# Two-layer trunk: attention, retention, gated feed-forward, spatial gating, final norm

A Trainium2 kernel in Tile, and a series of changes to it. Each change is traced through the code, then its result is given.

The matrix products of `up`, `down` and `v_unit` use a seven-product block scheme, in `down` with an eighth slot group, and each of their fp32 operands is split into a high and a low `F32R` part that TensorE multiplies in three passes (`mm3`). Every stage after `Heads` is a list of `Slot` objects, and `run` writes loads and preps ahead of the matmuls within the limits `N_RAW` and `N_SPLIT`. Raw rows arrive by DMA in `rp`, sums live in `sc`, split pieces and the norm gain in `sp`, large operands in the one-slot `q` tags, the residual in `h0` to `h3`, and products in PSUM banks `b0` to `b7`. Norms, transposes and final rows are hung on slots as `pre` hooks. Dependences follow the order in which the code writes its accesses, and a new tile of a tag waits until an earlier tile's last access frees a slot.

## The inputs

The reference program's inputs, by name, type and shape:

~~~text
x: float32 [1, 1024, 1024]
attn_norm_g: float32 [2, 1024]
ffn_norm_g: float32 [2, 1024]
ab_w_in: float32 [1, 1024, 4608]
ab_w_out: float32 [1, 1536, 1024]
ab_rel_bias: float32 [1, 8, 257]
c_w_in: float32 [1, 1024, 4096]
c_ln_g: float32 [1, 2048]
c_ln_b: float32 [1, 2048]
c_w_s: float32 [1, 8, 128, 128]
c_b_s: float32 [1, 8, 128]
c_w_out: float32 [1, 2048, 1024]
ffn_w_up: float32 [2, 1024, 5632]
ffn_conv_w: float32 [2, 3, 5632]
ffn_conv_b: float32 [2, 5632]
ffn_w_down: float32 [2, 2816, 1024]
final_norm_g: float32 [1024]
~~~

## The kernel

This version passes the check below. Parts that the changes do not touch are left out, as marked.

~~~python
import math
from contextlib import ExitStack
import concourse.bass as bass
import concourse.tile as tile
from concourse import mybir
from concourse.masks import make_identity
from concourse._compat import with_exitstack
F32 = mybir.dt.float32
F32R = mybir.dt.float32r
AF = mybir.ActivationFunctionType
ALU = mybir.AluOpType
PSUM = bass.MemoryType.PSUM
P = 128
T = 1024
NT = T // P
D = 1024
KT = D // P
EPS = 1e-6
NEG = -1e30
RH = 4
NF = 22
NG = 8
UNIT = 2048
GAMMA = [1.0 - 2.0 ** (-5 - h) for h in range(RH)]
class Slot:
    def __init__(self, loads, prep, mm, post=None, pieces=1):
        self.loads, self.prep, self.mm, self.post, self.pieces = loads, prep, mm, post, pieces
        self.pre = []
N_RAW, N_SPLIT, N_FILL = 7, 6, 2
class Stage2:
    def __init__(self, ctx, tc, ident, neghalf, small, dram, gains, const):
        self.tc, self.nc = tc, tc.nc
        self.ident, self.neghalf, self.small, self.dram, self.gains = ident, neghalf, small, dram, gains
        self.const = const
        def pool(name, bufs=1, **kw):
            return ctx.enter_context(tc.tile_pool(name=name, bufs=bufs, reuse_waits="tile", **kw))
        self.qp, self.hp, self.xp = pool("q"), pool("h"), pool("x")
        self.rp, self.scp, self.spp = pool("rp", N_RAW), pool("sc", 5), pool("sp", N_SPLIT)
        self.ps = pool("ps2", space=PSUM)
        self.raw_live = 0
    def q(self, i, name, dt=F32R):
        return self.qp.tile([P, 4, 512], dt, tag=f"q{i}", name=name)
    def hx(self, i, name):
        if i == 4:
            return self.xp.tile([P, 2, D], F32, tag="x", name=name)
        return self.hp.tile([P, 2, D], F32, tag=f"h{i}", name=name)
    def bank(self, i, name):
        return self.ps.tile([P, 512], F32, tag=f"b{i}", name=name)
    def load(self, src, name):
        self.raw_live += 1
        t = self.rp.tile([P, src.shape[-1]], F32, tag="rp", name=name)
        self.nc.sync.dma_start(t, src)
        return t
    def free(self, n=1):
        self.raw_live -= n
    def sum_(self, a, b, op, name, out=None):
        t = self.scp.tile([P, 512], F32, tag="sc", name=name) if out is None else out
        self.nc.vector.tensor_tensor(t, a, b, op)
        return t
    def split(self, src, name):
        s = self.spp.tile([P, 2, 512], F32R, tag="sp", name=name)
        self.nc.scalar.activation(s[:, 0, :], src, AF.Copy)
        self.nc.vector.tensor_tensor(s[:, 1, :], src, s[:, 0, :].bitcast(F32), ALU.subtract)
        return s
    def mm3(self, o, lh, ll, rh, rl, first, last):
        mm = self.nc.tensor.matmul
        mm(o, lh, rh, start=first, stop=False, skip_group_check=True)
        mm(o, lh, rl, start=False, stop=False, skip_group_check=True)
        mm(o, ll, rh, start=False, stop=last, skip_group_check=True)
    def acc(self, dst, src):
        self.nc.vector.tensor_tensor(dst, dst, src, ALU.add)
    def copy(self, dst, src):
        self.nc.scalar.activation(dst, src, AF.Copy)
    def run(self, slots):
        nl = np_ = held = 0
        for i, s in enumerate(slots):
            while True:
                if np_ < len(slots) and (np_ <= i or held + slots[np_].pieces <= N_SPLIT):
                    while nl <= np_:
                        slots[nl].loads()
                        nl += 1
                    slots[np_].prep()
                    held += slots[np_].pieces
                    np_ += 1
                elif nl < len(slots) and self.raw_live + 2 <= N_RAW:
                    slots[nl].loads()
                    nl += 1
                else:
                    break
            for f in s.pre:
                f()
            s.mm()
            held -= s.pieces
            if s.post is not None:
                s.post()
    BLOCKS = {"B11": (4, 5), "B21": (6, 12), "B22": (13, 7), "T1": (10, 11), "T2": (3, 8), "T3": (9, 0), "T4": (1, 2)}
    def begin_norm(self, n, h, spill):
        self.nn, self.h, self.spill = n, h, spill
        self.gb = self.spp.tile([P, D], F32, tag="sp", name=f"gain{n}")
        self.nc.gpsimd.dma_start(self.gb, self.gains[n].partition_broadcast(P))
        self.hn, self.B = {}, {}
    def block(self, key):
        if key not in self.B:
            self.B[key] = [self.q(i, f"{key}_{self.nn}_{j}") for j, i in enumerate(self.BLOCKS[key])]
        return self.B[key]
    def rstd(self, src, mul, add, name):
        v = self.small.tile([P, 1], F32, tag="var", name=f"var_{name}")
        r = self.small.tile([P, 1], F32, tag="rstd", name=f"rstd_{name}")
        self.nc.vector.tensor_scalar(v, src, mul, add, ALU.mult, ALU.add)
        self.nc.gpsimd.tensor_tensor(r, v, self.neghalf, ALU.pow)
        return r
    def norm_rows(self, src, dst, name):
        ss = self.small.tile([P, 1], F32, tag="ss", name=f"ss_{name}")
        self.nc.scalar.activation(dst, src, AF.Square, accum_out=ss)
        r = self.rstd(ss, 1.0 / D, EPS, name)
        self.nc.vector.scalar_tensor_tensor(dst, src, r, self.gb, ALU.mult, ALU.mult)
    def rows(self, tt):
        a, b = divmod(tt, 2)
        if b == 0:
            self.hn[a] = self.hx(4, f"hn{self.nn}_{a}")
        self.norm_rows(self.h[a][:, b, :], self.hn[a][:, b, :], f"n{self.nn}_{tt}")
        if self.spill is not None:
            self.nc.gpsimd.dma_start(self.spill[tt], self.h[a][:, b, :])
    def cols(self, tt):
        a, b = divmod(tt, 2)
        hn = self.hn[a][:, b, :]
        x = self.h[a][:, b, :].rearrange("p (k t) -> p k t", k=KT)
        for hf in range(2):
            p = self.bank(2 + hf, f"nt{self.nn}_{tt}_{hf}")
            for k in range(4):
                self.nc.tensor.transpose(p[:, k * P:(k + 1) * P], hn[:, (hf * 4 + k) * P:(hf * 4 + k + 1) * P],
                                         self.ident)
            pv = p.rearrange("p (k t) -> p k t", k=4)
            key = ("B11", "B21")[hf] if tt >= 4 else (None, "B22")[hf]
            if key is not None:
                hi, lo = self.block(key)
                c = slice(tt % 4 * P, tt % 4 * P + P)
                self.copy(hi[:, :, c], pv)
                self.nc.vector.tensor_tensor(lo[:, :, c], pv, hi[:, :, c].bitcast(F32), ALU.subtract)
            self.copy(x[:, hf * 4:hf * 4 + 4, :], pv)
    def sums(self, key, j):
        v = [t.rearrange("p b (k t) -> p b k t", k=KT) for t in (self.h[2 + j], self.h[j])]
        x11, x21, x12, x22 = v[0][:, :, 0:4], v[0][:, :, 4:8], v[1][:, :, 0:4], v[1][:, :, 4:8]
        out, a, b = {"T1": (x11, x12, x11), "T2": (x11, x22, x11), "T3": (x12, x22, x12), "T4": (x21, x21, x11)}[key]
        hi, lo = self.block(key)
        for c in range(2):
            o = out[:, c]
            self.nc.vector.tensor_tensor(o, a[:, c], b[:, c], ALU.subtract)
            t = slice((2 * j + c) * P, (2 * j + c + 1) * P)
            self.copy(hi[:, :, t], o)
            self.nc.vector.tensor_tensor(lo[:, :, t], o, hi[:, :, t].bitcast(F32), ALU.subtract)
    def down(self, tag, pairs, y, w, h_src):
        n_p = len(pairs)
        st = {}
        h = [None] * 4
        def res(base, name):
            return [self.q(i, f"{tag}{name}{k}", F32) for k, i in enumerate(base[:-(-n_p // 4)])]
        def at(tiles, n):
            return tiles[n // 4][:, n % 4, :]
        def ysrc(n, i, j):
            return y(pairs[n][j - 1], i - 1)
        def wsrc(n, i, j):
            f = pairs[n][i - 1]
            return w[f][:, (j - 1) * 512:j * 512]
        h_at = [1 + a * (n_p - 2) // 4 for a in range(4)]
        def load_h(a):
            h[a] = self.hx(a, f"{tag}h{a}")
            self.nc.sync.dma_start(h[a], h_src[2 * a:2 * a + 2].rearrange("t p d -> p t d"))
        def begin():
            st["VS"] = res((0, 1, 2), "vs")
            st["b11"] = res((3, 8, 9), "b11")
            st["VT"] = res((4, 5, 6), "vt")
            st["a22"] = res((7, 10, 11), "a22")
        ld, pc = {}, {}
        order = ["P1", "P5", "P6", "P3", "P7", "P4", "P2a", "P2b"]
        side = {"P1": 0, "P6": 0, "P7": 0, "P4": 0, "P5": 4, "P3": 4, "P2a": 4, "P2b": 4}
        tiles = {"P2a": (0, 1), "P2b": (2, 3)}
        fresh = ("P1", "P5", "P2a", "P2b")
        banks = {}
        def loads(pr, n):
            def get(what, src):
                ld[pr, n, what] = self.load(src, f"{tag}{pr}{what}{n}")
            if pr == "P1":
                if n == 0:
                    begin()
                self.nc.sync.dma_start(at(st["b11"], n), wsrc(n, 1, 1))
                get("a", ysrc(n, 1, 1))
            elif pr == "P5":
                self.nc.sync.dma_start(at(st["a22"], n), ysrc(n, 2, 2))
                get("a", ysrc(n, 2, 1))
                get("b", wsrc(n, 1, 2))
            elif pr == "P6":
                get("a", ysrc(n, 1, 1))
                get("b", wsrc(n, 2, 2))
            elif pr == "P3":
                get("a", ysrc(n, 1, 2))
                get("b", wsrc(n, 2, 2))
            elif pr == "P4":
                get("b", wsrc(n, 2, 1))
            elif pr in tiles:
                c0 = tiles[pr][0] * P
                get("a", ysrc(n, 1, 2)[:, c0:c0 + 2 * P])
                if pr == "P2a" and n < N_FILL:
                    get("b", wsrc(n, 2, 1))
        def prep(pr, n):
            a, b = ld.pop((pr, n, "a"), None), ld.pop((pr, n, "b"), None)
            self.free((a is not None) + (b is not None))
            sub, add = ALU.subtract, ALU.add
            vs, vt, b11, a22 = (at(st[k], n) for k in ("VS", "VT", "b11", "a22"))
            nm = f"{tag}{pr}_{n}"
            if pr == ("P2a" if n < N_FILL else "P4"):
                if n % 4 == 0:
                    st.setdefault("p2h", []).append(self.q((0, 1, 2)[n // 4], f"{tag}p2h{n // 4}"))
                    st.setdefault("p2l", []).append(self.q((3, 8, 9)[n // 4], f"{tag}p2l{n // 4}"))
                hi, lo = at(st["p2h"], n), at(st["p2l"], n)
                self.nc.scalar.activation(hi, b, AF.Copy)
                self.nc.vector.tensor_tensor(lo, b, hi.bitcast(F32), sub)
            if pr in tiles:
                t = self.scp.tile([P, 2, 256], F32R, tag="sc", name=nm + "l")
                self.nc.scalar.activation(t[:, 0, :], a, AF.Copy)
                self.nc.vector.tensor_tensor(t[:, 1, :], a, t[:, 0, :].bitcast(F32), sub)
                pc[pr, n] = t, (at(st["p2h"], n), at(st["p2l"], n))
                return
            if pr == "P1":
                s, t = a, b11
            elif pr == "P5":
                s, t = self.sum_(a, a22, add, "", vs), self.sum_(b, b11, sub, "", vt)
            elif pr == "P6":
                s, t = self.sum_(vs, a, sub, "", vs), self.sum_(b, vt, sub, "", vt)
            elif pr == "P3":
                s, t = self.sum_(a, vs, sub, nm + "s"), b
            elif pr == "P7":
                s, t = self.sum_(a22, vs, sub, "", vs), self.sum_(vt, b11, sub, nm + "t")
            else:
                s, t = a22, self.sum_(b, vt, sub, "", vt)
            sl, sr = self.split(s, nm + "l"), self.split(t, nm + "r")
            pc[pr, n] = sl, (sr[:, 0], sr[:, 1])
        def mm(pr, n):
            if pr == "P1" and n in h_at:
                load_h(h_at.index(n))
            mine = tiles.get(pr, range(4))
            if n == 0 and pr in fresh:
                for i in mine:
                    banks[side[pr] + i] = self.bank(side[pr] + i, f"{tag}{pr}b{i}")
            s, (th, tl) = pc.pop((pr, n))
            for i in mine:
                c = slice((i - mine[0]) * P, (i - mine[0]) * P + P)
                self.mm3(banks[side[pr] + i], s[:, 0, c], s[:, 1, c], th, tl, n == 0 and pr in fresh, n == n_p - 1)
        seq = [(pr, n) for pr in order for n in range(n_p)]
        fill = [("P2a", n) for n in range(N_FILL)]
        i = seq.index(("P4", 0))
        seq = seq[:i] + fill + [x for x in seq[i:] if x not in fill]
        where = {"P1": (0, 0), "P5": (1, 1), "P6": (0, 1), "P3": (0, 1), "P7": (1, 1), "P4": (1, 0), "P2a": (0, 0),
                 "P2b": (0, 0)}
        def add_h(pr, i):
            th, dh = where[pr]
            tt = 4 * th + i
            self.acc(h[tt // 2][:, tt % 2, dh * 512:dh * 512 + 512], banks[side[pr] + i])
        def post(pr, n):
            if n == n_p - 1 and pr != "P2b":
                for i in tiles.get(pr, range(4)):
                    add_h(pr, i)
        slots = [Slot(lambda pr=pr, n=n: loads(pr, n), lambda pr=pr, n=n: prep(pr, n), lambda pr=pr, n=n: mm(pr, n),
                      lambda pr=pr, n=n: post(pr, n), pieces=1 if pr in tiles else 2) for pr, n in seq]
        return slots, h, lambda i: add_h("P2b", i)
    def turn(self, n, slots, n_p, h, add_last, spill, following):
        first, last = slots[-2 * n_p + N_FILL:-n_p], slots[-n_p:]
        slots[-2 * n_p + N_FILL - 1].pre.append(lambda: self.begin_norm(n, h, spill))
        for i in range(4):
            first[min(i, n_p - N_FILL - 1)].pre.append(lambda tt=4 + i: self.rows(tt))
            (first + last)[i + 1].pre.append(lambda tt=4 + i: self.cols(tt))
        for i in range(2):
            last[i].pre.append(lambda tt=i: self.rows(tt))
            last[i + 1].pre.append(lambda tt=i: self.cols(tt))
        last[3].pre.append(lambda: self.sums("T1", 0))
        def second():
            with self.tc.high_priority(offset=400):
                for i in (2, 3):
                    add_last(i)
                    self.rows(i)
                for i in (2, 3):
                    self.cols(i)
        following[0].pre.append(second)
        return [lambda: self.sums("T1", 1)] + [lambda key=key: [self.sums(key, j) for j in range(2)]
                                               for key in ("T2", "T3", "T4")]
    UP_BANKS = {0: {"A": 0, "C": 1, "B": 6}, 1: {"A": 4, "C": 5, "B": 7}}
    C_BANKS = {0: {"A": 0, "C": 1, "B": 2}, 1: {"A": 4, "C": 5, "B": 3}}
    UP_B = {"P1": "B11", "P2": "B21", "P3": "B22", "P4": "T4", "P5": "T1", "P6": "T2", "P7": "T3"}
    def up(self, tag, n_units, wsrc, zs, done, turn, map_):
        raw, s1, s2, pc, bk, z = {}, {}, {}, {}, {}, {}
        early = lambda u: turn and u < 2
        def fetch(u, *quarters):
            for i in quarters:
                raw[u, i] = self.load(wsrc(u)[:, i * 512:i * 512 + 512], f"{tag}w{u}_{i}")
        def loads(pr, u):
            fetch(u, *{"P1": (0,), "P5": () if early(u) else (2, 3), "P2": (1,),
                       "P3": (2, 3) if early(u) else ()}.get(pr, ()))
        def prep(pr, u):
            nm = f"{tag}{pr}_{u}"
            sub = ALU.subtract
            if pr == "P3" and early(u):
                s1[u] = self.sum_(raw[u, 2], raw[u, 3], ALU.add, nm + "s1")
                s2[u] = self.sum_(s1[u], raw[u, 0], sub, nm + "s2")
                self.free(2)
            if pr == "P1":
                src = raw[u, 0]
            elif pr == "P2":
                src = raw[u, 1]
            elif pr == "P5" and early(u):
                src = s1[u]
            elif pr == "P5":
                src = s2[u] = self.sum_(raw[u, 2], raw[u, 3], ALU.add, nm)
                self.free()
            elif pr == "P6" and early(u):
                src = s2[u]
            elif pr == "P6":
                src = s2[u] = self.sum_(s2[u], raw[u, 0], sub, nm, s2[u])
                self.free()
            elif pr == "P7":
                src = self.sum_(raw[u, 3], s2[u], sub, nm)
            elif pr == "P3":
                src = self.sum_(raw[u, 1], s2[u], sub, nm)
                self.free()
            else:
                src = raw[u, 3]
                self.free()
            pc[pr, u] = self.split(src, nm + "l")
        def chain(pr, u):
            if early(u) and pr == "P3":
                return "C"
            return {"P1": "A", "P6": "A", "P7": "A", "P4": "A", "P5": "B", "P3": "B", "P2": "C"}[pr]
        def mm(pr, u):
            c = chain(pr, u)
            first = pr in ("P1", "P5", "P2") or (pr == "P3" and early(u))
            if first:
                bk[u, c] = self.bank(map_[u % 2][c], f"{tag}{pr}b{u}")
            s = pc.pop((pr, u))
            bh, bl = self.B[self.UP_B[pr]]
            for k in range(4):
                f = slice(k * P, k * P + P)
                self.mm3(bk[u, c], s[:, 0, f], s[:, 1, f], bh[:, k], bl[:, k], first and k == 0, k == 3)
        def post(pr, u):
            t0, t1 = slice(512, T), slice(0, 512)
            copy, acc = self.copy, self.acc
            steps = {"P1": ((0, t0, copy),), "P2": ((0, t0, acc),), "P5": ((1, t1, copy),), "P6": ((0, t1, copy),),
                     "P3": ((0, t1, acc),), "P7": ((1, t1, acc),), "P4": ((1, t0, copy),)}
            if early(u):
                steps["P3"] = ()
                steps["P7"] += ((0, t1, acc, "C"), (0, t1, acc, "B"))
            for j, t, how, *c in steps[pr]:
                if (u, j) not in z:
                    z[u, j] = zs(u, j)
                how(z[u, j][:, t], bk[u, c[0] if c else chain(pr, u)])
            if pr == ("P7" if early(u) else "P3"):
                done(u, 0, z[u, 0])
            elif pr == "P4":
                done(u, 1, z[u, 1])
        def slot(pr, u):
            return Slot(lambda: loads(pr, u), lambda: prep(pr, u), lambda: mm(pr, u), lambda: post(pr, u))
        order = [("P1", 0), ("P2", 0), ("P1", 1), ("P2", 1)]
        order += [(pr, u) for pr in (("P3", "P5", "P6", "P7") if turn else ("P5", "P6", "P7", "P3")) for u in range(2)]
        order.append(("P4", 0))
        for u in range(2, n_units):
            order += [("P1", u), ("P5", u), ("P4", u - 1), ("P6", u), ("P2", u), ("P7", u), ("P3", u)]
        order.append(("P4", n_units - 1))
        return [slot(*x) for x in order], order
    def hook_sums(self, slots, sums, at):
        for f, i in zip(sums, at):
            slots[i].pre.append(f)
class Heads:
    UNITS = ["qa", "qb", "kb", "vb", "ka", "vg0", "vg1", "vg2", "vg3"]
    RING = (6, 7, 8, 9, 12)
    def __init__(self, w, x, ab_in, bias_t, rot, rmask, rdec, y):
        self.w, self.nc, self.x, self.ab_in, self.bias_t, self.y = w, w.nc, x, ab_in, bias_t, y
        self.rmask = rmask
        d = w.dram
        self.qk_d = [d.tile([P, RH, 2, P], F32, name=f"qk_d{t}") for t in range(NT)]
        self.vb_d = d.tile([NT, P, 512], F32, name="vb_d")
        self.qkb_d = [[d.tile([2, P, T], F32, name=f"qkb_d{j}_{r}") for r in range(4)] for j in range(2)]
        self.small = w.small
        self.dec = w.const.tile([P, 2 * RH], F32, name="dec_sb")
        self.nc.gpsimd.dma_start(self.dec, rdec)
        self.rot_src = rot
        self.raws, self.pieces, self.tiles = [], {}, {}
        self.n_m = 0
    def load_piece(self):
        g = len(self.raws)
        if g < 8 * len(self.UNITS):
            self.raws.append(self.w.load(self.ab_in[g // 8, g % 8], f"abw{g}"))
    def split_piece(self, u, kt):
        g = 8 * u + kt
# ... lines 392 to 398 left out
        if kt % 2 == 0:
            self.tiles[g // 2] = self.w.q(self.RING[(g // 2) % 5], f"abs{g // 2}")
        s = self.tiles[g // 2][:, 2 * (kt % 2):2 * (kt % 2) + 2, :]
        raw = self.raws[g]
        self.w.free()
        self.nc.scalar.activation(s[:, 0, :], raw, AF.Copy)
        self.nc.vector.tensor_tensor(s[:, 1, :], raw, s[:, 0, :].bitcast(F32), ALU.subtract)
        self.pieces[u, kt] = s
    def begin(self):
        w, nc = self.w, self.nc
        w.gb = w.spp.tile([P, D], F32, tag="sp", name="gain0")
        self.xt, self.hn = {}, {}
        tags = {(0, 0): (0, 1), (1, 0): (2, 3), (0, 1): (4, 5), (1, 1): (10, 11)}
        def load_x(tt):
            if tt % 2 == 0:
                self.xt[tt // 2] = w.hx(tt // 2, f"x{tt // 2}")
            nc.sync.dma_start(self.xt[tt // 2][:, tt % 2, :], self.x[tt])
        load_x(0)
        nc.sync.dma_start(w.gb, w.gains[0].partition_broadcast(P))
        for _ in range(2):
            self.load_piece()
        load_x(1)
        for _ in range(3):
            self.load_piece()
        load_x(2)
        self.blk = {k: [w.q(i, f"hT{k[0]}{k[1]}_{j}") for j, i in enumerate(v)] for k, v in tags.items()}
        load_x(3)
        self.fix = w.hx(4, "fix")
        self.rot = self.fix[:, 0, :].rearrange("p (a t c) -> p a t c", a=2, t=NT)
        nc.sync.dma_start(self.rot, self.rot_src)
        for tt in range(4, NT):
            load_x(tt)
    def rows(self, tt):
        a, b = divmod(tt, 2)
        if b == 0:
            self.hn[a] = self.w.q(12 + a % 2, f"hn0_{a}", F32).rearrange("p (b c) d -> p b (c d)", b=2)
        self.w.norm_rows(self.xt[a][:, b, :], self.hn[a][:, b, :], f"n0_{tt}")
    def cols(self, tt):
        w = self.w
        hn = self.hn[tt // 2][:, tt % 2, :]
        c = slice((tt % 4) * P, (tt % 4) * P + P)
        for hf in range(2):
            p = w.bank(6 + hf, f"nt0_{tt}_{hf}")
            for k in range(4):
                self.nc.tensor.transpose(p[:, k * P:(k + 1) * P], hn[:, (hf * 4 + k) * P:(hf * 4 + k + 1) * P], w.ident)
            pv = p.rearrange("p (k t) -> p k t", k=4)
            hi, lo = self.blk[hf, tt // 4]
            w.copy(hi[:, :, c], pv)
            self.nc.vector.tensor_tensor(lo[:, :, c], pv, hi[:, :, c].bitcast(F32), ALU.subtract)
    def m_bank(self, name):
        self.n_m += 1
        return self.w.bank(6 + self.n_m % 2, name)
# ... lines 451 to 469 left out
    def stage(self, name, dt=F32):
        return self.w.rp.tile([P, 512], dt, tag="rp", name=name)
    def ev_qa(self, name, t, p, which=0):
        nc, DVE = self.nc, self.nc.vector
        z, y = self.stage(f"z{name}_{t}"), self.w.scp.tile([P, 512], F32, tag="sc", name=f"rt{name}_{t}")
# ... lines 475 to 484 left out
    def ev_ka(self, name, t, p):
        self.ev_qa(name, t, p, 1)
    def ev_vb(self, name, t, p):
        z = self.stage(f"z{name}_{t}")
        self.w.copy(z, p)
        self.nc.gpsimd.dma_start(self.vb_d[t], z)
# ... lines 491 to 499 left out
    def ev_kb(self, name, t, p):
        self.ev_qb(name, t, p, 1)
    def ev_vg(self, name, t, p):
        nc = self.nc
        h = int(name[2])
        z = self.w.scp.tile([P, 512], F32, tag="sc", name=f"z{name}_{t}")
# ... lines 506 to 515 left out
    def load_pair(self, r):
        w, nc = self.w, self.nc
        q, k = self.qkb_d[0][r], self.qkb_d[1][r]
        self.qs[r] = w.hp.tile([P, 2, T], F32R, tag="h0", name=f"qs{r}")
        for e in range(2):
            k2 = self.k2[r, e] = w.hp.tile([P, 2, T], F32R, tag=f"h{1 + e}", name=f"k2_{r}_{e}")
# ... lines 522 to 531 left out
    def load_v(self, r):
        self.nc.sync.dma_start(self.vt[:, 0, :].rearrange("p (t c) -> p t c", t=NT),
                               self.vb_d[:, :, r * P:r * P + P].rearrange("t p c -> p t c"))
    def soft(self, i, e):
        w, nc = self.w, self.nc
        DVE = nc.vector
# ... lines 538 to 544 left out
        pr = w.spp.tile([P, D], F32, tag="sp", name=f"pr{i}_{e}")
        mx = self.small.tile([P, 2], F32, tag="mx", name=f"mx{i}_{e}")
        sm = self.small.tile([P, 1], F32, tag="sm", name=f"sm{i}_{e}")
# ... lines 548 to 559 left out
    def turn(self, i, e):
        w = self.w
        pr, b0, nb = self.probs.pop((i, e))
        pts = w.spp.tile([P, D], F32, tag="sp", name=f"pts{i}_{e}")
        for c, (lo, hi) in enumerate(((0, min(nb, 3)), (3, nb))):
            if lo < hi:
                pt = w.bank(4 + c, f"pt{i}_{e}_{c}")
                for b in range(lo, hi):
                    self.nc.tensor.transpose(pt[:, (b - lo) * P:(b - lo + 1) * P], pr[:, b * P:(b + 1) * P], w.ident)
                w.copy(pts[:, lo * P:hi * P], pt[:, :(hi - lo) * P])
        self.ptss[i, e] = pts, b0, nb
# ... lines 571 to 612 left out
    def ret_o(self, c):
        nc = self.nc
        DVE = nc.vector
# ... lines 616 to 628 left out
        bs_ = self.small.tile([P, 6], F32, tag="bn", name=f"bn{c}")
        mv = self.small.tile([P, 2], F32, tag="mv", name=f"mv{c}")
# ... lines 631 to 658 left out
    def run(self):
        self.begin()
        self.rows(0)
        for kt in range(KT):
            self.split_piece(0, kt)
        self.cols(0)
        n_u = len(self.UNITS)
        att, i = [], 0
        for r in range(4):
            att += list(range(NT * r, NT * r + NT)) + [None]
        first = 8 * 4 + 1
        ret_first = 8 * 5
        for u in range(n_u):
            for t in range(NT):
                n = 8 * u + t
                if u == 0 and t + 1 < NT:
                    self.rows(t + 1)
                hooks = {}
                if n == first - 1:
                    self.attention_begin()
                    self.load_pair(0)
                    self.load_v(0)
                if n == ret_first - 1:
                    self.retention_begin()
                    self.ret_load(0)
                k = n - first
                if 0 <= k <= len(att):
                    prev = att[k - 1] if k > 0 else None
                    cur = att[k] if k < len(att) else None
                    if prev is not None:
                        hooks[0] = [lambda i=prev: self.turn(i, 0)]
                        hooks[4] = [lambda i=prev: self.turn(i, 1)]
                        hooks[7] = [lambda i=prev: self.value(i)]
                        if prev % NT == NT - 1 and prev + 1 < 4 * NT:
                            hooks[7].append(lambda r=prev // NT + 1: self.load_v(r))
                    if cur is not None:
                        hooks[2] = [lambda i=cur: self.soft(i, 0)]
                        hooks[5] = [lambda i=cur: self.soft(i, 1)]
                        if cur % NT == NT - 1 and cur + 1 < 4 * NT:
                            hooks[5].append(lambda r=cur // NT + 1: self.load_pair(r))
                if n >= ret_first:
                    for pos, fs in zip((1, 3, 6), self.ret_step(n - ret_first)):
                        hooks[pos] = hooks.get(pos, []) + fs
                self.unit_slot(u, t, hooks)
                if u == 0 and t + 1 < NT:
                    self.cols(t + 1)
                if u == 0:
                    for kt in {6: (0, 1), 7: (2, 3, 4, 5, 6, 7)}.get(t, ()):
                        self.split_piece(1, kt)
                elif t < 4:
                    self.split_piece(u + 1, t)
                elif t == 7:
                    for kt in range(4, 8):
                        self.split_piece(u + 1, kt)
        assert first + len(att) < 8 * n_u
        last = RH * NT - 1
        return [self.ret_step(n) for n in range(RH * NT, RH * NT + 3)]
@with_exitstack
def trunk(ctx, tc, x, ab_in, ab_out, c_v, c_u, c_out, up, down, gains, conv, bias_t, ln_g, ln_b,
          w_st, b_s, rot, rmask, rdec, out):
    nc = tc.nc
    PE, ACT, DVE, POOL = nc.tensor, nc.scalar, nc.vector, nc.gpsimd
    const = ctx.enter_context(tc.tile_pool(name="const", bufs=1))
    dram = ctx.enter_context(tc.tile_pool(name="dram", bufs=1, space=bass.MemoryType.DRAM))
    ident = const.tile([P, P], F32, name="ident")
    make_identity(nc, ident)
    neghalf = const.tile([P, 1], F32, name="neghalf")
    DVE.memset(neghalf, -0.5)
    y_ab = [[dram.tile([P, 512], F32, name=f"y_ab{f}_{i}") for i in range(2)] for f in range(12)]
    small = ctx.enter_context(tc.tile_pool(name="small2", bufs=2, reuse_waits="tile"))
    w = Stage2(ctx, tc, ident, neghalf, small, dram, gains, const)
    tail = Heads(w, x, ab_in, bias_t, rot, rmask, rdec, y_ab).run()
    y_f = [dram.tile([NF, P, T], F32, name=f"y_f{i}") for i in range(2)]
    y_c = dram.tile([2 * NG, P, T], F32, name="y_c")
    v_dram = dram.tile([NT, P, 2048], F32, name="v_dram")
    h_dram = [dram.tile([NT, P, D], F32, name=f"h_dram{i}") for i in range(3)]
# ... lines 735 to 747 left out
        def zs(u, j):
            key, row = ((-1, j), u) if u < 2 else ((u, 0), j)
            if key not in zt:
                zt[key] = take(f"z{layer}_{u}_{j}")
            return zt[key][:, row, :]
        def done(u, j, z):
            if j == 0:
                a[u] = take(f"a{layer}_{u}")
            c = cws[layer][:, j * NF + u, :]
            o = a[u][:, j, :]
            ACT.activation(o, z, AF.Identity, bias=c[:, 3:4], scale=c[:, 2:3])
            DVE.scalar_tensor_tensor(o[:, 1:], z[:, :T - 1], c[:, 1:2], o[:, 1:], ALU.mult, ALU.add)
            DVE.scalar_tensor_tensor(o[:, 2:], z[:, :T - 2], c[:, 0:1], o[:, 2:], ALU.mult, ALU.add)
            if j == 0:
                ACT.activation(o, o, AF.Gelu_apprx_tanh)
            else:
                DVE.tensor_tensor(o, a[u][:, 0, :], o, ALU.mult)
                POOL.dma_start(y_f[layer][u], o)
        return w.up(f"u{layer}", NF, lambda u: up[layer, u], zs, done, True, w.UP_BANKS)
    def ffn_down(layer, src):
        return w.down(f"d{layer}", [(n, n + NF // 2) for n in range(NF // 2)], halves(y_f[layer]),
                      [down[layer, f] for f in range(NF)], src)
    def sgu():
        cp = ctx.enter_context(tc.tile_pool(name="sgu", bufs=1, reuse_waits="tile"))
        stats = cp.tile([P, NT, 4, 6], F32, name="stats")
        mv = cp.tile([P, NT, 2], F32, name="ln_mv")
        rs = cp.tile([P, NT], F32, name="ln_rs")
        lng = cp.tile([P, 2 * NG], F32, name="lng")
# ... lines 776 to 778 left out
        def v_unit(u):
            A, B = ((0, 1, 4, 5), (6, 7, 2, 3))[::1 if u == 0 else -1]
# ... lines 781 to 784 left out
            def loads(pr, k):
                for q in need[pr]:
                    j, kh = int(q[0]) - 1, int(q[1]) - 1
                    raw[pr, k, q] = w.load(c_v[u, j, kh * 4 + k], f"v{u}{pr}{q}_{k}")
            def prep(pr, k):
                r = [raw.pop((pr, k, q)) for q in need[pr]]
                w.free(len(r))
                nm = f"v{u}{pr}_{k}"
                if pr == "P5":
                    src = s2[k] = w.sum_(r[0], r[1], ALU.add, nm)
                elif pr == "P6":
                    src = w.sum_(s2[k], r[0], ALU.subtract, nm, s2[k])
                elif pr == "P3":
                    src = w.sum_(r[0], s2[k], ALU.subtract, nm, s2[k])
                elif pr == "P7":
                    src = w.sum_(r[0], r[1], ALU.subtract, nm)
                else:
                    src = r[0]
                pc[pr, k] = w.split(src, nm + "l")
            def mm(pr, k):
                first = pr in ("P1", "P5", "P2")
                s = pc.pop((pr, k))
                bh, bl = w.B[w.UP_B[pr]]
                for i in range(4):
                    if first and k == 0:
                        bk[pr, i] = w.bank(side[pr][i], f"v{u}{pr}b{i}")
                    o = bk[{"P6": "P1", "P7": "P1", "P4": "P1", "P3": "P5"}.get(pr, pr), i]
                    c = slice(i * P, i * P + P)
                    w.mm3(o, bh[:, k, c], bl[:, k, c], s[:, 0], s[:, 1], first and k == 0, k == 3)
            quarter = {"P1": ("11", w.copy), "P2": ("11", w.acc), "P5": ("22", w.copy), "P6": ("12", w.copy),
                       "P3": ("12", w.acc), "P7": ("22", w.acc), "P4": ("21", w.copy)}
            def post(pr, k):
                if k < 3:
                    return
                qn, how = quarter[pr]
                if qn not in z:
                    z[qn] = w.hx(next(tags), f"vz{u}_{qn}")
                zt = z[qn].rearrange("p a (b c) -> p (a b) c", b=2)
                for i in range(4):
                    how(zt[:, i, :], bk[{"P6": "P1", "P7": "P1", "P4": "P1", "P3": "P5"}.get(pr, pr), i])
                if pr in ("P2", "P3", "P7", "P4"):
                    j, th = int(qn[0]) - 1, 2 - int(qn[1])
                    ACT.activation(zt, zt, AF.Gelu_apprx_tanh)
                    for i in range(4):
                        DVE.bn_stats(stats[:, 4 * th + i, 2 * u + j, :], zt[:, i, :])
                    c0 = 1024 * u + 512 * j
                    POOL.dma_start(v_dram[4 * th:4 * th + 4, :, c0:c0 + 512].rearrange("t p c -> p t c"), zt)
            def slot(pr, k):
                return Slot(lambda: loads(pr, k), lambda: prep(pr, k), lambda: mm(pr, k), lambda: post(pr, k))
# ... lines 834 to 844 left out
        def mix(g):
            wT = cp.tile([P, P], F32, tag="wT", bufs=2, name=f"wT{g}")
            POOL.dma_start(wT, w_st[g])
            DVE.memset(wT[64:P, 0:64], 0.0)
            bb = cp.tile([P, 256], F32, tag="bb", bufs=1, name=f"bb{g}")
            POOL.dma_start(bb, ln_b[g].partition_broadcast(P))
            bs = cp.tile([P, P], F32, tag="bs", bufs=2, name=f"bs{g}")
# ... lines 852 to 854 left out
            for tt in range(NT):
                DVE.tensor_scalar(vn[:, tt, :], vn[:, tt, :], mv[:, tt, 0:1], rs[:, tt:tt + 1],
                                  ALU.subtract, ALU.mult)
            ts[g] = w.hx(2 * (g % 2) + 1, f"t{g}")
            for ct in range(2):
                cs = slice(ct * P, ct * P + P)
                ep = w.bank(6, f"ep{g}_{ct}")
                PE.matmul(ep[:, :P], bb[:, cs], wT, start=True, stop=True)
                e = cp.tile([P, P], F32, tag="e", bufs=2, name=f"e{g}_{ct}")
                DVE.tensor_tensor(e, ep[:, :P], bs, ALU.add)
                for q in range(2):
                    m = w.bank(7 - q, f"mx{g}_{ct}_{q}")
                    for nb in range(4):
                        PE.matmul(m[:, nb * P:(nb + 1) * P], vn[:, 4 * q + nb, cs], wT, start=True, stop=True)
                    DVE.scalar_tensor_tensor(
                        ts[g][:, ct, q * 512:q * 512 + 512].rearrange("p (b i) -> p b i", b=4),
                        m.rearrange("p (b i) -> p b i", b=4), lng[:, 2 * g + ct:2 * g + ct + 1],
                        e[:, None, :].to_broadcast([P, 4, P]), ALU.mult, ALU.add)
        def done(g, j, z):
            ACT.activation(z, z, AF.Gelu_apprx_tanh)
            DVE.tensor_tensor(z, z, ts[g][:, j, :], ALU.mult)
            POOL.dma_start(y_c[2 * g + j], z)
        zc = {}
        def zs(g, j):
            if g not in zc:
                zc[g] = w.hx(2 * (g % 2), f"zc{g}")
            return zc[g][:, j, :]
        u_slots, order = w.up("cu", NG, lambda g: c_u[g], zs, done, False, w.C_BANKS)
        u_slots[0].pre.append(norm_stats)
        for g in range(NG):
            u_slots[order.index(("P7" if g < 2 else "P6", g))].pre.append(lambda g=g: mix(g))
        return slots + u_slots
    def halves(y):
        return lambda f, i: y[f][:, i * 512:i * 512 + 512]
# ... lines 889 to 891 left out
    for n, step in enumerate(tail):
        s_ab[n].pre.append(lambda step=step: [f() for fs in step for f in fs])
    s_u0, _ = ffn_up(0)
    sums = w.turn(1, s_ab, n_ab, h_ab, last_ab, h_dram[0], s_u0)
# ... lines 896 to 900 left out
    s_co, h_co, last_co = w.down("co", [(n, n + NG) for n in range(NG)], halves(y_c), [c_out[f] for f in range(2 * NG)],
                                 h_dram[1])
    s_u1, _ = ffn_up(1)
    sums = w.turn(3, s_co, NG, h_co, last_co, h_dram[2], s_u1)
    w.hook_sums(s_u1, sums, (1, 3, 5, 7))
    s_d1, h_d1, last_d1 = ffn_down(1, h_dram[2])
    def finish(tt):
        a, b = divmod(tt, 2)
        if b == 0:
            w.hn[a] = w.q(12 + a % 2, f"fin{a}", F32)
        t = w.hn[a].rearrange("p (b c) d -> p b (c d)", b=2)[:, b, :]
        w.norm_rows(h_d1[a][:, b, :], t, f"fin{tt}")
        nc.sync.dma_start(out[tt], t)
    n_d = NF // 2
    n_a = n_d - N_FILL
    s_d1[-n_d - n_a - 1].pre.append(lambda: w.begin_norm(4, h_d1, None))
    for i in range(6):
        s_d1[(2 * i + 1 if i < 4 else n_a + 2 * i - 7) - n_d - n_a].pre.append(lambda tt=(4 + i) % 8: finish(tt))
    w.run(s_ab + s_u0 + s_d0 + s_c + s_co + s_u1 + s_d1)
    with tc.high_priority(offset=400):
        for i in (2, 3):
            last_d1(i)
            finish(i)
def const2_tile(ctx, tc, shape, name):
    pool = ctx.enter_context(tc.tile_pool(name=name + "p", bufs=1, reuse_waits="tile"))
    return pool.tile(shape, F32, name=name)
def _layout(inp):
    import numpy as np
    f = np.float32
# ... lines 930 to 945 left out
    d["gains"] = np.stack([a["attn_norm_g"][0], a["ffn_norm_g"][0], a["attn_norm_g"][1], a["ffn_norm_g"][1],
                           a["final_norm_g"]])
    cw = np.concatenate([a["ffn_conv_w"], a["ffn_conv_b"][:, None, :]], axis=1)
    d["conv"] = cw.reshape(2, 4, 2 * NF, P).transpose(0, 3, 2, 1)
    i, c = ar(P)[:, None], ar(256)[None, :]
    d["bias_t"] = a["ab_rel_bias"][0][:, np.minimum(256 + i - c, 256)]
    d["ln_g"] = a["c_ln_g"][0].reshape(2 * NG, P).T
# ... lines 953 to 955 left out
    inv = (f(1.0) / (f(10000.0) ** np.linspace(0.0, 1.0, 64, dtype=f))).astype(f)
    ang = (ar(T).astype(f)[:, None] * inv[None, :]).astype(np.float64)
    tab = np.stack([np.cos(ang), np.sin(ang)]).astype(f).reshape(2, NT, P, 64)
    d["rot"] = tab.transpose(2, 0, 1, 3)
    lg = [math.log1p(-2.0 ** (-5 - h)) for h in range(RH)]
    j, i = ar(P)[:, None], ar(P)[None, :]
    m = np.zeros((P, RH, P), np.float64)
    dec = np.zeros((P, 2 * RH), np.float64)
    for h in range(RH):
        e = np.where(i >= j, np.exp(-P * lg[h]), np.exp(lg[h] * (2.0 * (j - i) - P)))
        m[:, h, :] = np.where((j >= 64) & (i < 64), 0.0, e)
        dec[:, h] = np.exp(lg[h] * (P - 1.0 - ar(P))) * 128 ** -0.5
        dec[:, RH + h] = 4.0 * EPS * np.exp(-2.0 * lg[h] * (ar(P) + 1.0))
    d["rmask"], d["rdec"] = m.astype(f), dec.astype(f)
    return d
_ORDER = ["x", "ab_in", "ab_out", "c_v", "c_u", "c_out", "up", "down", "gains", "conv", "bias_t", "ln_g", "ln_b",
          "w_st", "b_s", "rot", "rmask", "rdec"]
def kernel(**inputs):
# ... lines 974 to 981 left out
    for name in _ORDER:
        arr = _np.ascontiguousarray(d[name])
        arrays[f"in_{name}_dram"] = arr
        args.append(nc.dram_tensor(f"in_{name}_dram", arr.shape, _mybir.dt.from_np(arr.dtype), kind="ExternalInput").ap())
    args.append(nc.dram_tensor("out_0_dram", (NT, P, D), F32, kind="ExternalOutput").ap())
# ... lines 987 to 991 left out
~~~

## The check

Each version is built for the chip and then run in the instruction-level simulator with its race detector on. The run must end, and the outputs must be finite and agree with the reference within bounds. A version can fail by a data race (a PSUM bank conflict among them), a semaphore race, a deadlock, NaN or inf, wrong values, a read of memory that it has not written, or a refusal by the build. The simulator fills memory that was never written with NaN and refuses most reads of bytes that still belong to an earlier tile. Tile gives a tile its slot at its first write; tiles of one tag take their slots in the order in which the code first writes them, while other ready work may be reordered; a deadlock over slots is found when the kernel is built.

## Change 1, to the kernel above

~~~diff
--- before.py
+++ after.py
@@ -274,12 +274,11 @@
             last[i + 1].pre.append(lambda tt=i: self.cols(tt))
         last[3].pre.append(lambda: self.sums("T1", 0))
         def second():
-            with self.tc.high_priority(offset=400):
-                for i in (2, 3):
-                    add_last(i)
-                    self.rows(i)
-                for i in (2, 3):
-                    self.cols(i)
+            for i in (2, 3):
+                add_last(i)
+                self.rows(i)
+            for i in (2, 3):
+                self.cols(i)
         following[0].pre.append(second)
         return [lambda: self.sums("T1", 1)] + [lambda key=key: [self.sums(key, j) for j in range(2)]
                                                for key in ("T2", "T3", "T4")]
~~~

The change removes the `tc.high_priority(offset=400)` block around `second()` in `turn`, so its `add_last`, `rows` and `cols` calls run at the order in which they are written. Two things are to be checked: whether `sp` and `sc` tiles first written before `second()` can all obtain slots while `gb` is still held, and whether `cols` takes banks `b2` and `b3` only after their previous tiles have been read.

`begin_norm` writes `gb` on the last P4 slot, and `gb` holds one of six `sp` slots until `rows(3)` reads it. At `following[0]`, `run` may have written six pieces ahead of `second()`: five fit beside `gb` and the sixth waits. `second()` asks for no `sp` or `sc` tile, and the P2b pieces it depends on were written in `sc` before any tile of the following slots. So `gb` is freed without the sixth piece.

In `s_u0` the two P3 preps write six `sc` tiles into five slots. The first P3's difference is read only by its own split, the fifth piece, so its slot passes to the sixth tile.

`add_last(i)` is `add_h("P2b", i)`; `side["P2b"]` is 4, so it reads `b6` and `b7`. `cols` takes `b2` and `b3`, whose previous tiles `cols(1)` reads, and each one-slot tag waits for that. In `s_u0` and `s_u1`, `b6` and `b7` are next claimed by the `mm` of P5, which `run` calls after `second()`; `v_unit` too claims its banks in `mm`. `add_last` still precedes `rows` on `h[1]`. Priority orders ready work only, so every value stands.

Verdict: it passes the check.

Result: the version passed the check.

## Change 2, on top of change 1

This one passes the check and is taken as given; a later change starts from it.

~~~diff
--- before.py
+++ after.py
@@ -162,10 +162,10 @@
         def wsrc(n, i, j):
             f = pairs[n][i - 1]
             return w[f][:, (j - 1) * 512:j * 512]
-        h_at = [1 + a * (n_p - 2) // 4 for a in range(4)]
-        def load_h(a):
-            h[a] = self.hx(a, f"{tag}h{a}")
-            self.nc.sync.dma_start(h[a], h_src[2 * a:2 * a + 2].rearrange("t p d -> p t d"))
+        def begin_h():
+            for a in range(4):
+                h[a] = self.hx(a, f"{tag}h{a}")
+                self.nc.sync.dma_start(h[a], h_src[2 * a:2 * a + 2].rearrange("t p d -> p t d"))
         def begin():
             st["VS"] = res((0, 1, 2), "vs")
             st["b11"] = res((3, 8, 9), "b11")
@@ -200,21 +200,12 @@
             elif pr in tiles:
                 c0 = tiles[pr][0] * P
                 get("a", ysrc(n, 1, 2)[:, c0:c0 + 2 * P])
-                if pr == "P2a" and n < N_FILL:
-                    get("b", wsrc(n, 2, 1))
         def prep(pr, n):
             a, b = ld.pop((pr, n, "a"), None), ld.pop((pr, n, "b"), None)
             self.free((a is not None) + (b is not None))
             sub, add = ALU.subtract, ALU.add
             vs, vt, b11, a22 = (at(st[k], n) for k in ("VS", "VT", "b11", "a22"))
             nm = f"{tag}{pr}_{n}"
-            if pr == ("P2a" if n < N_FILL else "P4"):
-                if n % 4 == 0:
-                    st.setdefault("p2h", []).append(self.q((0, 1, 2)[n // 4], f"{tag}p2h{n // 4}"))
-                    st.setdefault("p2l", []).append(self.q((3, 8, 9)[n // 4], f"{tag}p2l{n // 4}"))
-                hi, lo = at(st["p2h"], n), at(st["p2l"], n)
-                self.nc.scalar.activation(hi, b, AF.Copy)
-                self.nc.vector.tensor_tensor(lo, b, hi.bitcast(F32), sub)
             if pr in tiles:
                 t = self.scp.tile([P, 2, 256], F32R, tag="sc", name=nm + "l")
                 self.nc.scalar.activation(t[:, 0, :], a, AF.Copy)
@@ -235,9 +226,16 @@
                 s, t = a22, self.sum_(b, vt, sub, "", vt)
             sl, sr = self.split(s, nm + "l"), self.split(t, nm + "r")
             pc[pr, n] = sl, (sr[:, 0], sr[:, 1])
+            if pr == "P4":
+                if n % 4 == 0:
+                    st.setdefault("p2h", []).append(self.q((0, 1, 2)[n // 4], f"{tag}p2h{n // 4}"))
+                    st.setdefault("p2l", []).append(self.q((3, 8, 9)[n // 4], f"{tag}p2l{n // 4}"))
+                hi, lo = at(st["p2h"], n), at(st["p2l"], n)
+                self.nc.scalar.activation(hi, b, AF.Copy)
+                self.nc.vector.tensor_tensor(lo, b, hi.bitcast(F32), sub)
         def mm(pr, n):
-            if pr == "P1" and n in h_at:
-                load_h(h_at.index(n))
+            if n == 0 and pr == "P1":
+                begin_h()
             mine = tiles.get(pr, range(4))
             if n == 0 and pr in fresh:
                 for i in mine:
@@ -246,10 +244,6 @@
             for i in mine:
                 c = slice((i - mine[0]) * P, (i - mine[0]) * P + P)
                 self.mm3(banks[side[pr] + i], s[:, 0, c], s[:, 1, c], th, tl, n == 0 and pr in fresh, n == n_p - 1)
-        seq = [(pr, n) for pr in order for n in range(n_p)]
-        fill = [("P2a", n) for n in range(N_FILL)]
-        i = seq.index(("P4", 0))
-        seq = seq[:i] + fill + [x for x in seq[i:] if x not in fill]
         where = {"P1": (0, 0), "P5": (1, 1), "P6": (0, 1), "P3": (0, 1), "P7": (1, 1), "P4": (1, 0), "P2a": (0, 0),
                  "P2b": (0, 0)}
         def add_h(pr, i):
@@ -261,14 +255,14 @@
                 for i in tiles.get(pr, range(4)):
                     add_h(pr, i)
         slots = [Slot(lambda pr=pr, n=n: loads(pr, n), lambda pr=pr, n=n: prep(pr, n), lambda pr=pr, n=n: mm(pr, n),
-                      lambda pr=pr, n=n: post(pr, n), pieces=1 if pr in tiles else 2) for pr, n in seq]
+                      lambda pr=pr, n=n: post(pr, n), pieces=1 if pr in tiles else 2) for pr in order for n in range(n_p)]
         return slots, h, lambda i: add_h("P2b", i)
     def turn(self, n, slots, n_p, h, add_last, spill, following):
-        first, last = slots[-2 * n_p + N_FILL:-n_p], slots[-n_p:]
-        slots[-2 * n_p + N_FILL - 1].pre.append(lambda: self.begin_norm(n, h, spill))
+        first, last = slots[-2 * n_p:-n_p], slots[-n_p:]
+        slots[-2 * n_p - 1].pre.append(lambda: self.begin_norm(n, h, spill))
         for i in range(4):
-            first[min(i, n_p - N_FILL - 1)].pre.append(lambda tt=4 + i: self.rows(tt))
-            (first + last)[i + 1].pre.append(lambda tt=4 + i: self.cols(tt))
+            first[i].pre.append(lambda tt=4 + i: self.rows(tt))
+            first[i + 1].pre.append(lambda tt=4 + i: self.cols(tt))
         for i in range(2):
             last[i].pre.append(lambda tt=i: self.rows(tt))
             last[i + 1].pre.append(lambda tt=i: self.cols(tt))
@@ -344,13 +338,12 @@
             steps = {"P1": ((0, t0, copy),), "P2": ((0, t0, acc),), "P5": ((1, t1, copy),), "P6": ((0, t1, copy),),
                      "P3": ((0, t1, acc),), "P7": ((1, t1, acc),), "P4": ((1, t0, copy),)}
             if early(u):
-                steps["P3"] = ()
-                steps["P7"] += ((0, t1, acc, "C"), (0, t1, acc, "B"))
-            for j, t, how, *c in steps[pr]:
+                steps.update({"P3": ((0, t1, copy),), "P5": ((1, t1, copy), (0, t1, acc)), "P6": ((0, t1, acc),)})
+            for j, t, how in steps[pr]:
                 if (u, j) not in z:
                     z[u, j] = zs(u, j)
-                how(z[u, j][:, t], bk[u, c[0] if c else chain(pr, u)])
-            if pr == ("P7" if early(u) else "P3"):
+                how(z[u, j][:, t], bk[u, chain(pr, u)])
+            if pr == ("P6" if early(u) else "P3"):
                 done(u, 0, z[u, 0])
             elif pr == "P4":
                 done(u, 1, z[u, 1])
@@ -911,15 +904,13 @@
         w.norm_rows(h_d1[a][:, b, :], t, f"fin{tt}")
         nc.sync.dma_start(out[tt], t)
     n_d = NF // 2
-    n_a = n_d - N_FILL
-    s_d1[-n_d - n_a - 1].pre.append(lambda: w.begin_norm(4, h_d1, None))
+    s_d1[-2 * n_d - 1].pre.append(lambda: w.begin_norm(4, h_d1, None))
     for i in range(6):
-        s_d1[(2 * i + 1 if i < 4 else n_a + 2 * i - 7) - n_d - n_a].pre.append(lambda tt=(4 + i) % 8: finish(tt))
+        s_d1[(2 * i + 1 if i < 4 else n_d + 2 * i - 7) - 2 * n_d].pre.append(lambda tt=(4 + i) % 8: finish(tt))
     w.run(s_ab + s_u0 + s_d0 + s_c + s_co + s_u1 + s_d1)
-    with tc.high_priority(offset=400):
-        for i in (2, 3):
-            last_d1(i)
-            finish(i)
+    for i in (2, 3):
+        last_d1(i)
+        finish(i)
 def const2_tile(ctx, tc, shape, name):
     pool = ctx.enter_context(tc.tile_pool(name=name + "p", bufs=1, reuse_waits="tile"))
     return pool.tile(shape, F32, name=name)
~~~

## Change 3, on top of change 2

~~~diff
--- before.py
+++ after.py
@@ -26,7 +26,7 @@
     def __init__(self, loads, prep, mm, post=None, pieces=1):
         self.loads, self.prep, self.mm, self.post, self.pieces = loads, prep, mm, post, pieces
         self.pre = []
-N_RAW, N_SPLIT, N_FILL = 7, 6, 2
+N_RAW, N_SPLIT = 7, 6
 class Stage2:
     def __init__(self, ctx, tc, ident, neghalf, small, dram, gains, const):
         self.tc, self.nc = tc, tc.nc
@@ -210,7 +210,7 @@
                 t = self.scp.tile([P, 2, 256], F32R, tag="sc", name=nm + "l")
                 self.nc.scalar.activation(t[:, 0, :], a, AF.Copy)
                 self.nc.vector.tensor_tensor(t[:, 1, :], a, t[:, 0, :].bitcast(F32), sub)
-                pc[pr, n] = t, (at(st["p2h"], n), at(st["p2l"], n))
+                pc[pr, n] = t, (vs.bitcast(F32R), vt.bitcast(F32R))
                 return
             if pr == "P1":
                 s, t = a, b11
~~~

The change deletes `N_FILL` and makes the P2a and P2b matmuls take `vs` and `vt`, bitcast to `F32R`, as their right-hand pieces in place of `p2h` and `p2l`. Two things are to be checked: whether `vs` and `vt` hold the high and low parts of `wsrc(n, 2, 1)` at those matmuls, and whether `VS` and `VT` still own their `q` slots once `p2h` and the norm blocks are written.

`vs` is last written by P7 as `self.sum_(a22, vs, sub, "", vs)` and `vt` by P4 as `self.sum_(b, vt, sub, "", vt)`. Neither holds the high or the low part of `wsrc(n, 2, 1)`, so P2a and P2b would form wrong products. That fault needs a run; slots are settled earlier, when the kernel is built.

`VS` lies in one-slot tags `q0` to `q2`, and the P4 preps claim the same tags for `p2h`. The diff makes the P2a and P2b matmuls, which follow every P4, readers of `VS`. So the first `p2h` tile waits in `q0` for n = 0 to 3, and the second in `q1` for n = 4 to 7.

Each P4 `b` is read by the writes of `hi` and `lo`, which now wait. In `ffn_down`, n_p is 11, so `b` of n = 0 to 6 fill all seven `rp` slots and n = 7 gets none. P2a's `a` tiles come later in that tag. Without `a` no P2a piece exists, its matmul cannot read `vs`, and `q0` is never freed: the circle is closed.

Verdict: it deadlocks.

Result: the version deadlocked.

~~~text
DeadlockException: Deadlock detected!
Tile bb1_13382 (needed by I-13383, InstDMACopy from kernel.py::842) is waiting for a slot of tag 'bb' of pool 'sgu' (bufs=1); all of that tag's slots are held by bb0_13310.
Tile wT2_13571 (needed by I-13572, InstDMACopy from kernel.py::839) is waiting for a slot of tag 'wT' of pool 'sgu' (bufs=2); all of that tag's slots are held by wT0_13307, wT1_13379.
Tile bs2_13576 (needed by I-13577, InstDMACopy from kernel.py::844) is waiting for a slot of tag 'bs' of pool 'sgu' (bufs=2); all of that tag's slots are held by bs0_13312, bs1_13384.
Tile d0p2h0_11123 (needed by I-11125, InstActivation from kernel.py::234) is waiting for a slot of tag 'q0' of pool 'q' (bufs=1); all of that tag's slots are held by d0vs0_9575.
[cut]
~~~

## Change 4, to the kernel above

~~~diff
--- before.py
+++ after.py
@@ -345,13 +345,12 @@
             steps = {"P1": ((0, t0, copy),), "P2": ((0, t0, acc),), "P5": ((1, t1, copy),), "P6": ((0, t1, copy),),
                      "P3": ((0, t1, acc),), "P7": ((1, t1, acc),), "P4": ((1, t0, copy),)}
             if early(u):
-                steps["P3"] = ()
-                steps["P7"] += ((0, t1, acc, "C"), (0, t1, acc, "B"))
-            for j, t, how, *c in steps[pr]:
+                steps.update({"P3": ((0, t1, copy),), "P5": ((1, t1, copy), (0, t1, acc)), "P6": ((0, t1, acc),)})
+            for j, t, how in steps[pr]:
                 if (u, j) not in z:
                     z[u, j] = zs(u, j)
-                how(z[u, j][:, t], bk[u, c[0] if c else chain(pr, u)])
-            if pr == ("P7" if early(u) else "P3"):
+                how(z[u, j][:, t], bk[u, chain(pr, u)])
+            if pr == ("P6" if early(u) else "P3"):
                 done(u, 0, z[u, 0])
             elif pr == "P4":
                 done(u, 1, z[u, 1])
@@ -912,15 +911,13 @@
         w.norm_rows(h_d1[a][:, b, :], t, f"fin{tt}")
         nc.sync.dma_start(out[tt], t)
     n_d = NF // 2
-    n_a = n_d - N_FILL
-    s_d1[-n_d - n_a - 1].pre.append(lambda: w.begin_norm(4, h_d1, None))
+    s_d1[-2 * n_d - 1].pre.append(lambda: w.begin_norm(4, h_d1, None))
     for i in range(6):
-        s_d1[(2 * i + 1 if i < 4 else n_a + 2 * i - 7) - n_d - n_a].pre.append(lambda tt=(4 + i) % 8: finish(tt))
+        s_d1[(2 * i + 1 if i < 4 else n_d + 2 * i - 7) - 2 * n_d].pre.append(lambda tt=(4 + i) % 8: finish(tt))
     w.run(s_ab + s_u0 + s_d0 + s_c + s_co + s_u1 + s_d1)
-    with tc.high_priority(offset=400):
-        for i in (2, 3):
-            last_d1(i)
-            finish(i)
+    for i in (2, 3):
+        last_d1(i)
+        finish(i)
 def const2_tile(ctx, tc, shape, name):
     pool = ctx.enter_context(tc.tile_pool(name=name + "p", bufs=1, reuse_waits="tile"))
     return pool.tile(shape, F32, name=name)
~~~

The change accumulates early units' `z[u, 0]` at P3, P5 and P6 and calls `done` after P6, re-indexes the final `begin_norm` and `finish` hooks on `s_d1`, and removes high priority from the ending. Two things are to be checked: whether `z[u, 0]` has received every bank when `done` reads it, and whether P4's `add_h` into `h_d1` precedes the first hooked `finish`.

For early units the order is P1, P2, P3, P5, P6, P7. P1 copies and P2 adds the `t0` half of `z[u, 0]`. Then P3 copies chain "C" into `t1`, P5 adds "B", and P6 adds "A", which holds P1 plus P6. P7 and P4 touch only `z[u, 1]`. All three `t1` terms are therefore in place when `done(u, 0, z[u, 0])` follows P6.

`s_d1` has n_d = 11, and `down` still places two P2a slots before P4. Its last 31 slots are eleven P4 at -31 to -21, nine P2a at -20 to -12 and eleven P2b. The new index for i = 0 is 1 - 2 * 11 = -21, which is P4 with n = 10.

`run` executes that slot's `pre` before its `mm` and `post`, and P4's `add_h` is in the `post` of n = 10. `finish(4)` thus reads `h_d1[2][:, 0, :]` first, and the later add must wait for that read. Output rows 512 to 639 lack P4's sum in columns 0 to 511 and are normalised from incomplete data.

Verdict: it gives wrong values.

Result: the version gave wrong values.

~~~text
output 0 (1, 1024, 1024): relative error 5.395e-02 (under 2e-2 is asked for); farthest at (0, 527, 170): 0.08460844308137894 for 10.127860069274902
~~~
